# A change to a kernel

A Trainium2 kernel in Tile. Each change is traced through the code before it is run; then its result is given, and at the end why.

## The inputs

From the reference program:

~~~python
D_MODEL = 1024
BATCH = 1
SEQ = 1024
DEPTH = 2
GRID_W = 64
EPS = 1e-6
ROPE_THETA = 10000.0
Q_BLOCK = 128
MLA_HEADS = 6
MLA_NOPE = 64
MLA_ROPE = 32
MLA_V = 64
MLA_QK = MLA_NOPE + MLA_ROPE
Q_LORA = 256
KV_LORA = 128
MLA_WIDTH = MLA_HEADS * MLA_V
NA_HEADS = 6
NA_DIM = 64
NA_WIDTH = NA_HEADS * NA_DIM
NA_KR_MAX = 8
NA_KC = 16
DIFF_HEADS = 4
DIFF_QK = 32
DIFF_V = 2 * DIFF_QK
DIFF_WIDTH = DIFF_HEADS * DIFF_V
MIX_WIDTH = MLA_WIDTH + NA_WIDTH + DIFF_WIDTH
IN_SIZES = (Q_LORA, KV_LORA, MLA_ROPE, 3 * NA_WIDTH, 3 * DIFF_WIDTH, MLA_WIDTH, NA_WIDTH, DIFF_WIDTH)
N_IN = sum(IN_SIZES)
IN_SPLITS = tuple(sum(IN_SIZES[:i + 1]) for i in range(len(IN_SIZES) - 1))
PLE_DIM = 256
N_EVEN = (DEPTH + 1) // 2
N_ODD = DEPTH // 2
S5_WIDTH = D_MODEL // 2
S5_GROUP = 16
S5_GROUPS = S5_WIDTH // S5_GROUP
S5_STATE = 64
SB_HEAD_DIM = 64
SB_HEADS = (D_MODEL // 2) // SB_HEAD_DIM
SB_WIDTH = SB_HEADS * SB_HEAD_DIM
MIX_WIDTH_2 = S5_WIDTH + SB_WIDTH
D_FF = 4 * D_MODEL
def setup_inputs(seed=0):
    out = dict(first_inputs(seed))
    for name, value in second_inputs(seed + 1).items():
        if name != "x":
            out[name + "_2"] = value
    return out
def setup_inputs(seed=0):
    import zlib
    import numpy as np
    out = dict(_drawn_inputs(seed))
    spreads = {}
    factors = {'q_lat_g': 8.0,
     'kv_lat_g': 2.734,
     'mla_q_g': 8.0,
     'mla_k_g': 8.0,
     'na_q_g': 7.105,
     'na_k_g': 6.53,
     'na_rpb': 3.197,
     'diff_q_g': 6.57,
     'diff_k_g': 5.433,
     'lam_q1': 4.147,
     'lam_k1': 3.453,
     'lam_q2': 8.0,
     'lam_k2': 8.0,
     's5_lambda_re_2': 200.0,
     's5_lambda_im_2': 27.384,
     's5_log_dt_2': 27.336,
     's5_b_re_2': 37.288,
     's5_b_im_2': 37.76,
     's5_c_re_2': 38.376,
     's5_c_im_2': 36.408}
    for name, (base, spread) in spreads.items():
        noise = np.random.default_rng([zlib.crc32(name.encode()), seed]).standard_normal(out[name].shape)
        drawn = base * np.exp(spread * noise) if base else spread * noise
        out[name] = __import__('jax').numpy.asarray(drawn.astype(out[name].dtype))
    for name, factor in factors.items():
        out[name] = (out[name] * factor).astype(out[name].dtype)
    return out
~~~

## The kernel

This version passes the check below. Parts that the changes do not touch are left out, as marked.

~~~python
import math
from contextlib import ExitStack
import numpy as np
import concourse.bass as bass
import concourse.tile as tile
from concourse import mybir
F32 = mybir.dt.float32
F32R = mybir.dt.float32r
AF = mybir.ActivationFunctionType
ALU = mybir.AluOpType
AX = mybir.AxisListType
PSUM = bass.MemoryType.PSUM
DRAM = bass.MemoryType.DRAM
S = 1024
NT = 8
# ... lines 16 to 22 stand in the diff
NA_NB = [4, 4, 5, 5, 5, 5, 4, 4]
def host_tables():
    f = np.float32
    inv = (10000.0 ** (-np.arange(0, 32, 2, dtype=f) / f(32))).astype(f)
    ang = (np.arange(S, dtype=f)[:, None] * inv[None, :]).astype(f)
    rope = np.concatenate([np.cos(ang), np.sin(ang)], axis=1).astype(f)
    eye = np.eye(128, dtype=f)
    col = np.arange(64)
    cs = np.clip(col - 8, 0, 48)
# ... lines 32 to 48 left out
class FeatT:
# ... lines 50 to 59 left out
    def tok(self, w, kk, t):
        return self.page(w, kk, t)[:, kk % 2, (t % 4) * 128:(t % 4) * 128 + 128]
    def half(self, w, kk, n):
        return self.page(w, kk, n * 4)[:, kk % 2, :]
class TokT(FeatT):
# ... lines 65 to 70 left out
    def tok(self, w, kk, t):
        return self.page(w, kk, t)[:, kk, :]
# ... lines 73 to 75 left out
class Weights:
    def __init__(self, N, parts, K, cols, colscale=None, kper=None, pre=None):
# ... lines 78 to 81 left out
        self.new = N.half if self.kper * cols <= 512 else N.page
# ... lines 83 to 88 left out
    def split(self, j, eng=None):
        N = self.N
        raw = self.raw.pop(j)
        if self.pre is not None:
            self.pre(raw, j)
        if self.colscale is not None:
# ... lines 95 to 100 left out
    def steps(self, ahead=2):
        n = -(-self.K // self.kper)
        out = []
        for j in range(n + ahead):
            if j < n:
                out.append(lambda j=j: self.load(j))
            if j >= ahead:
                out.append(lambda j=j - ahead: self.split(j))
        return out
    def hi(self, k):
        return self.h[k // self.kper][:, k % self.kper, :]
    def lo(self, k):
        return self.l[k // self.kper][:, k % self.kper, :]
class Stage:
    def __init__(self, prep=(), items=(), name="", lead=None):
        self.prep, self.items, self.name, self.lead = list(prep), list(items), name, lead
class Net:
    def __init__(self, tc, I, out, ctx, npages=43, nhalf=10):
        self.tc, self.nc, self.I, self.out = tc, tc.nc, I, out
        self.pg = ctx.enter_context(tc.tile_pool(name="pg", bufs=npages))
        self.hp = ctx.enter_context(tc.tile_pool(name="hp", bufs=nhalf))
# ... lines 122 to 147 stand in the diff
                want = -(-len(nxt) * max(j + 1 - (n - lead), 0) // lead)
# ... lines 149 to 160 stand in the diff
        return [(a, b)[w][j] for _, w, j in k]
    def note(self, tag, t):
        if self.reg is not None:
            self.reg[tag].append(t.name)
        return t
    def page(self, dt=F32, shape=(128, 1024), name="pg_"):
        return self.note("pg", self.pg.tile(list(shape), dt, tag="pg", name=name))
    def half(self, dt=F32, shape=(128, 512), name="hp_"):
        return self.note("hp", self.hp.tile(list(shape), dt, tag="hp", name=name))
    def small(self, shape, dt=F32, name="sm_", bufs=1):
        return self.sm.tile(list(shape), dt, tag=name, name=name, bufs=bufs)
    def mm(self, cols=512):
        return self.ps.tile([128, cols], F32, tag="mm", name="mm", bufs=4)
    def big(self):
        return self.ps.tile([128, 2, 512], F32, tag="S", name="S", bufs=2)
    def acc(self):
        if self.odd is None:
# ... lines 178 to 181 left out
    def tp(self, dt=F32):
        return self.ps.tile([128, 4, 128], dt, tag="mm", name="tp", bufs=4)
    def scratch(self, shape, dt=F32, name="d"):
        return self.dr.tile(list(shape), dt, name=name, tag=name)
    def dma(self, out, in_, pin=False):
        out = out.bitcast(F32) if out.dtype == F32R else out
        in_ = in_.bitcast(F32) if in_.dtype == F32R else in_
        d = self.nc.sync.dma_start(out, in_)
        return self.tc.keep_in_program_order(d) if pin else d
    def mm3(self, ps, terms):
        n = 3 * len(terms)
        i = 0
        for ah, al, bh, bl in terms:
            for a, b in ((ah, bh), (ah, bl), (al, bh)):
                self.nc.tensor.matmul(ps, a, b, start=(i == 0), stop=(i == n - 1))
                i += 1
    def split_sb(self, hi, lo, src, eng=None):
        self.nc.scalar.copy(hi, src)
        (eng or self.nc.gpsimd).tensor_sub(lo, src, hi.bitcast(F32))
    def split_ps(self, hi, lo, ps):
        self.nc.scalar.copy(hi, ps)
        self.nc.vector.tensor_sub(lo, ps, hi.bitcast(F32))
    def weights(self, src, cols, colscale=None):
        def load(raw, k, n):
            self.dma(raw, src[k * 128:(k + n) * 128].rearrange("(k p) n -> p k n", p=128))
        return Weights(self, load, src.shape[0], cols, colscale)
    def setup(self):
        nc, I = self.nc, self.I
# ... lines 210 to 222 left out
        rope = self.small([128, NT, 32], name="rope")
        self.dma(rope, I["rope"].rearrange("(t p) d -> p t d", p=128))
        self.cos, self.sin = rope[:, :, 0:16], rope[:, :, 16:32]
    def rsqrt(self, r, ss):
        V = self.nc.vector
        self.nc.scalar.activation(r, ss, AF.Ln, bias=self.eps)
        self.nc.scalar.activation(r, r, AF.Exp, scale=-0.5)
        yield
        V.scalar_tensor_tensor(ss, ss, EPS, r, op0=ALU.add, op1=ALU.mult)
        V.scalar_tensor_tensor(ss, ss, -0.5, r, op0=ALU.mult, op1=ALU.mult)
        V.scalar_tensor_tensor(r, ss, 1.5, r, op0=ALU.add, op1=ALU.mult)
    def sigmoid(self, out, x, scale=1.0):
        nc = self.nc
        nc.vector.tensor_scalar(out, x, scale, -40.0, op0=ALU.mult, op1=ALU.max)
        nc.scalar.activation(out, out, AF.Exp, scale=-1.0)
        nc.scalar.activation(out, out, AF.Ln, bias=1.0)
        yield
        nc.vector.scalar_tensor_tensor(out, x, -scale, out, op0=ALU.mult, op1=ALU.max)
        nc.scalar.activation(out, out, AF.Exp, scale=-1.0)
        yield
    def norm_scale(self, h, A, B):
        nc = self.nc
        x = self.page(name="xn")
        ss = self.small([128, 1], name="n_ss", bufs=4)
        r = self.small([128, 1], name="n_r", bufs=4)
        nc.scalar.activation(x, h, AF.Square, scale=1.0 / 32, accum_out=ss)
        yield
        yield from self.rsqrt(r, ss)
        nc.vector.scalar_tensor_tensor(x, h, r, A, op0=ALU.mult, op1=ALU.mult)
        if B is not None:
# ... lines 253 to 264 left out
        def f():
            h = get(t)
            yield
            x = yield from self.norm_scale(h, A(), B())
            yield
            self.turn(x, t, hT)
        return f
    def ada_silu(self):
# ... lines 273 to 276 left out
        for _ in self.sigmoid(s, c):
            pass
        nc.vector.tensor_mul(s, s, c)
    def ada_rows(self):
        nc, I = self.nc, self.I
# ... lines 282 to 291 left out
        def begin(j):
            ps[j] = [self.mm() for _ in range(2)]
# ... lines 294 to 326 left out
    def ada_steps(self, i, res, js=(0, 1, 2)):
        nc, I = self.nc, self.I
        st = {}
# ... lines 330 to 340 left out
        def fin(j):
# ... lines 342 to 367 left out
    def gain_row(self, src, n, name, scale=1.0):
# ... lines 369 to 375 left out
        self.nc.vector.scalar_tensor_tensor(g, g, scale, h, op0=ALU.mult, op1=ALU.mult)
# ... lines 377 to 389 left out
    def headnorm(self, ps, nh, d):
# ... lines 391 to 394 left out
        ss = self.small([128, 16], name="hss", bufs=4)[:, :nh]
        r = self.small([128, 16], name="hr", bufs=4)[:, :nh]
        nc.scalar.copy(x, psv)
        nc.scalar.activation(sq, psv, AF.Square, scale=d ** -0.5)
        yield
        nc.vector.reduce_sum(ss, sq, axis=AX.X)
# ... lines 401 to 403 left out
    def proj(self, hT, W, t, cols, p=None):
# ... lines 405 to 419 left out
    def lat_item(self, t, hT, W, L):
        nc = self.nc
        def f():
            p = self.proj(hT, W, t, 416)
            yield
            c = self.half(F32, (128, 416), name="lc")
            nc.scalar.copy(c, p)
            ss = self.small([128, 2], name="l_ss", bufs=6)
            r = self.small([128, 2], name="l_r", bufs=6)
            x = self.half(F32, (128, 416), name="lx")
            for j, (a, b) in enumerate(((256, 384), (0, 256))):
                nc.scalar.activation(x[:, a:b], p[:, a:b], AF.Square, scale=(b - a) ** -0.5, accum_out=ss[:, j:j + 1])
            nc.scalar.activation(x[:, 384:416], p[:, 384:416], AF.Square, scale=96 ** -0.5, accum_out=L["pe2"][:, t:t + 1])
            yield
            yield from self.rsqrt(r, ss)
            nc.vector.scalar_tensor_tensor(x[:, 0:256], c[:, 0:256], r[:, 1:2], L["qlat"], op0=ALU.mult, op1=ALU.mult)
            nc.vector.scalar_tensor_tensor(x[:, 256:384], c[:, 256:384], r[:, 0:1], L["kvlat"], op0=ALU.mult, op1=ALU.mult)
            kpe = self.small([128, 1, 32], name="kpe", bufs=2)
            nc.gpsimd.tensor_mul(kpe[:, 0, :], c[:, 384:416], L["kg"][:, 64:96])
            self.rope(L["kper"][:, t:t + 1, :], kpe, t, 1, nc.gpsimd)
            yield
            tp = self.tp()
            for j in range(3):
                nc.tensor.transpose(tp[:, j, :], x[:, j * 128:j * 128 + 128], self.eye)
            if t % 2 == 0:
                L["lat", t // 2] = [self.page(F32R, (128, 2, 3, 128), name="lat" + w) for w in "hl"]
            lh, ll = L["lat", t // 2]
            self.split_ps(lh[:, t % 2], ll[:, t % 2], tp[:, 0:3, :])
# ... lines 448 to 499 left out
        def f():
            p = self.proj(hT, W, t, cols)
            yield
            nall = sum(nh for _, nh, *_ in heads)
            d = heads[0][2]
            x = yield from self.headnorm(p, nall, d)
            for c0, nh, d, G, rot in heads:
                if G is not None:
                    v = x[:, c0 // d:c0 // d + nh, :]
                    self.nc.gpsimd.tensor_mul(v, v, G.unsqueeze(1).to_broadcast([128, nh, d]))
            if heads[0][4]:
                yield
                z = self.half(F32, (128, nall, d), name="rx")
                self.rope(z, x, t, nall, self.nc.vector)
                x = z
            yield
            self.head_turn(x.rearrange("p h d -> p (h d)"), t, nall * d // 128, dst)
        return f
    def v_item(self, t, hT, W, nh, dst):
        def f():
            p = self.proj(hT, W, t, nh * 64).rearrange("p (b a d) -> p a b d", a=2, d=64)
            yield
            self.v_store([p[:, 0], p[:, 1]], nh, t, dst)
        return f
    def v_plain(self, t, hT, W, nh, dst):
        def f():
            p = self.proj(hT, W, t, nh * 64)
            yield
            v = self.half(F32, (128, nh * 64), name="vst")
            self.nc.scalar.copy(v, p)
            self.dma(dst[t], v)
        return f
    def gate_item(self, W, b, n, hT, dst):
        def f():
            bs = slice(b * 128, b * 128 + 128)
            p = self.mm()
            self.mm3(p, [(W.hi(k)[:, bs], W.lo(k)[:, bs], hT.half("h", k, n), hT.half("l", k, n)) for k in range(8)])
            yield
            x = self.half(name="gx")
            g = self.half(name="gate")
            self.nc.scalar.copy(x, p)
            yield from self.sigmoid(g, x)
            self.nc.vector.tensor_mul(g, x, g)
            self.dma(dst[:, n * 512:n * 512 + 512], g)
        return f
    def project1(self, i, hT, early=None):
        I = self.I
        w_in = I["w_in"][i]
        D = {k: self.scratch(s, F32, name=f"{k}{i}") for k, s in {
# ... lines 549 to 551 left out
        L = {}
# ... lines 553 to 568 left out
        for key, src, K, d in (("uq", uq, 2, 96), ("ukv", ukv, 1, 128)):
# ... lines 570 to 577 left out
        W = W0 = self.weights(w_in[:, 0:416], 416)
# ... lines 579 to 585 left out
        stages = [Stage(ws, [self.lat_item(t, hT, W, L) for t in range(NT)], "lat")]
        for c in (1, 0):
            W = self.weights(w_in[:, 2336 + c * 512:2848 + c * 512], 512)
            items = []
# ... lines 590 to 593 left out
        W = self.weights(w_in[:, 2080:2336], 256)
# ... lines 595 to 601 left out
        W = self.weights(w_in[:, 1568:2080], 512)
        stages.append(Stage([gains2] + W.steps(), qk(W, 512, heads((0, 8, 32, "dq", True), (256, 8, 32, "dk", True)), D["dqk"]), "dqk"))
        W = self.weights(w_in[:, 416:800], 384)
        stages.append(Stage(W.steps(), qk(W, 384, heads((0, 6, 64, "nq", False)), D["nq"]), "nq"))
        W = self.weights(w_in[:, 800:1184], 384)
        stages.append(Stage(W.steps(), qk(W, 384, heads((0, 6, 64, "nk", False)), D["nk"]), "nk"))
        W = self.weights(w_in[:, 1184:1568], 384)
        stages.append(Stage(W.steps(), [self.v_item(t, hT, W, 6, D["nv"]) for t in range(NT)], "nv"))
        return D, stages
    def head_rows(self, src, h, d, ws, name):
# ... lines 612 to 614 left out
        step = src.ap[0][0]
# ... lines 616 to 626 left out
        nc.scalar.activation(P, P, AF.Exp, bias=nm[:, 0:1], scale=-1.0, accum_out=nm[:, 1:2])
# ... lines 628 to 678 left out
    def attn_stages(self, nh, blk0, loads, tile, pairs_terms, V_src, D, mixT, sub=None, gates=True, subs=1, zero=False, lag=1, lag2=1, plain=False):
        nc = self.nc
        stages = []
        ctx = {}
        for h in range(nh):
            pair, par = h // 2, h % 2
            T = {}
# ... lines 686 to 701 left out
            def item(qt, s, h=h, T=T, pair=pair, par=par):
# ... lines 703 to 746 left out
    def mla_stages(self, D, mixT):
        nc = self.nc
        def loads(h, T):
            idx = (h % 2) * 3 + h // 2
            def one(nm, w):
                T[nm, w] = self.page(F32R, (128, S), name=nm + "T")
                self.dma(T[nm, w][0:96], D[nm][idx, w])
            return [lambda nm=nm, w=w: one(nm, w) for nm in ("mq", "mk") for w in range(2)]
        def tile(h, T, qt, X, s):
            qs = slice(qt * 128, qt * 128 + 128)
# ... lines 757 to 763 left out
        return self.attn_stages(6, 0, loads, tile, self.full_pair, D["mv"], D, mixT, lag=1, lag2=1)
    def na_bias(self, i):
        R = self.scratch([6, 17, 127], name=f"rpb{i}")
        def f():
            z = self.half(F32, (128, 128), name="rz")
            self.nc.gpsimd.memset(z, 0.0)
            self.dma(R.rearrange("h j x -> (h j) x"), z[0:102, 0:127])
            x = self.half(F32, (128, 2, 31), name="rz")[0:90]
            self.dma(x[:, 0, :], self.I["na_rpb"][i].rearrange("h j x -> (h j) x"))
            self.nc.gpsimd.tensor_scalar(x[:, 1, :], x[:, 0, ::-1], 1.0, 0.0, op0=ALU.mult, op1=ALU.add)
            self.rrow = x
# ... lines 775 to 777 left out
    def na_stages(self, D, mixT, E):
# ... lines 779 to 799 left out
        def tile(h, T, qt, X, s):
            nb, base = NA_NB[qt], NA_BASE[qt]
            hw = nb * 64
            qs = slice(qt * 128, qt * 128 + 128)
# ... lines 804 to 808 left out
            if 2 <= qt <= 5:
                bias = T["Bi"].rearrange("p (c s) k -> p c (s k)", c=2)
            else:
                j0 = 2 * base - 2 * qt + 7
                bias = T["Bt"][:, j0:j0 + 8, :].rearrange("p (c s) k -> p c (s k)", c=2)
            nm = self.small([128, 2], name="sx", bufs=8)
            Sb = self.page(F32, (128, 2, hw), name="P")
            nc.vector.tensor_tensor_reduce(Sb, sp[:, :, 0:hw], bias, 1.0, 3.0e38, op0=ALU.add, op1=ALU.min, accum_out=nm[:, 0:1])
            yield
            P = X["P"] = Sb.rearrange("p a b -> p (a b)")
            nc.scalar.activation(P, P, AF.Exp, bias=nm[:, 0:1], scale=-1.0, accum_out=nm[:, 1:2])
            nc.vector.reciprocal(nm[:, 1:2], nm[:, 1:2])
            self.rescale(P, nm[:, 1:2])
        def pair(q0):
# ... lines 823 to 826 left out
            tt = [(b, b - kb0, slice(0, 256)) for b in both]
            tt += [(b, b - kb0, slice(0, 128)) for b in ls[0] if b not in ls[1]]
            tt += [(b, b - kb0, slice(128, 256)) for b in ls[1] if b not in ls[0]]
            return spec, tt
        return self.attn_stages(6, 3, loads, tile, pair, D["nv"], D, mixT, lag=3, lag2=1)
    def diff_stages(self, i, D, mixT):
        nc, I = self.nc, self.I
        lam_init = 0.8 - 0.6 * math.exp(-0.3 * i)
        C = {}
# ... lines 836 to 857 left out
        def tile(h, T, qt, X, s):
            qs = slice(qt * 128, qt * 128 + 128)
# ... lines 860 to 863 left out
            if s == 1:
                (P0, f0), (P1, f1) = X.pop(0), X.pop(1)
                self.rescale(P1, f1, C["nlam"])
                if qt % CM:
                    self.rescale(P0, f0)
                    nc.gpsimd.tensor_add(P0, P0, P1)
                else:
                    yield
                    nc.vector.scalar_tensor_tensor(P0, P0, f0, P1, op0=ALU.mult, op1=ALU.add)
                X["P"] = P0
        def sub(M):
            sq = self.half(name="dsq")
            nc.scalar.activation(sq, M, AF.Square)
            yield
            p = self.mm()
            nc.tensor.matmul(p, self.sub, sq, start=True, stop=True)
            yield
            nc.scalar.activation(sq, p, AF.Ln, bias=self.eps)
            nc.scalar.activation(sq, sq, AF.Exp, scale=-0.5)
            yield
            nc.vector.tensor_mul(M, M, sq)
            nc.vector.tensor_scalar_mul(M, M, C["sg"])
# ... lines 886 to 898 stand in the diff
                        self.tc.keep_in_program_order(nc.scalar.preload_act_table_set(TABLES))
                    if n == 0:
# ... lines 901 to 907 stand in the diff
                        yield from fin(t, hs.pop(t))
                return f
            items = [item(t) for t in range(NT)]
            if n == 0:
                items = [None] * pad + items
            stages.append(Stage(W.steps(), items, f"out{n}"))
        return stages
    def rows(self, src, name):
        p = self.page(name=name)
        self.dma(p, bcast(src))
        return p
    def block1(self):
        I = self.I
        src = I["x"][0]
        hT = FeatT(self, "hT")
        mods = [self.scratch([3, 1024], name=f"mods{i}") for i in range(2)]
        hx, C = {}, {}
        def ldx(t, src=src):
            hx[t] = self.page(name="h")
            self.dma(hx[t], src[t * 128:t * 128 + 128])
        def ldm(i):
            C["A"], C["B"] = self.rows(mods[i][1], "mA"), self.rows(mods[i][0], "mB")
        def ldgate(i):
            C["gate"] = self.rows(mods[i][2], "mg")
# ... lines 932 to 935 left out
        D, st = self.project1(0, hT, early)
        begun = {}
        def norm0(t, hT=hT):
            return self.norm_item(t, lambda t: hx.pop(t), lambda: C["A"], lambda: C["B"], hT)()
        def begin(t):
            begun[t] = norm0(t)
            for _ in range(3):
                next(begun[t])
        pre = [self.ada_silu, early[0], lambda: ldx(0)] + loads + early[1:5] + [lambda t=t: ldx(t) for t in range(1, NT)]
        pre += [lambda: C.update(P)] + products + [lambda: begin(0)] + early[5:] + [lambda: begin(1)] + ends
        stages = [Stage(pre, [lambda t=t: begun.pop(t) if t in begun else norm0(t) for t in range(NT)], "norm")]
        for i in range(2):
            if i == 1:
                D, st = self.project1(i, hT)
            nf, E = self.na_bias(i)
            st[3].prep += nf
            stages += st
            if i == 0:
                ad = self.ada_steps(0, mods[0], (2,)) + self.ada_steps(1, mods[1])
                for j in range(4, 8):
                    st[j].prep += ad[(j - 4) * len(ad) // 4:(j - 3) * len(ad) // 4]
            mixT = FeatT(self, "mx")
            df = self.diff_stages(i, D, mixT)
            na = self.na_stages(D, mixT, E)
            ml = self.mla_stages(D, mixT)
            if i == 1:
                T = self.s5_scratch()
                tb, steps = self.s5_tables(T)
                steps = [steps[j * 5:j * 5 + 5] for j in range(4)]
                for j in range(4):
                    st[4 + j].prep = self.mixed(st[4 + j].prep, tb[j * len(tb) // 4:(j + 1) * len(tb) // 4])
                df[0].prep += steps[0]
            stages += df + na + ml
            hs = self.scratch([S, 1024], name=f"h{i}")
            setattr(self, f"h{i}", hs)
            nhT = FeatT(self, "hT")
            def fin(t, h, nhT=nhT, hs=hs):
# ... lines 973 to 977 left out
            so = self.out_stages(I["w_out"][i], mixT, lambda: C["gate"], src, fin)
            if i == 1:
                so[1].prep += steps[1]
                self.s5_later = [("v1", steps[2]), ("q0", steps[3])]
            so[0].prep.insert(0, lambda i=i: ldgate(i))
            so[1].prep.append((lambda: ldm(1)) if i == 0 else ldln)
            stages += so
            src, hT = hs, nhT
        return stages, src, hT, T
    def s5_tables(self, T):
        nc, I = self.nc, self.I
# ... lines 989 to 991 left out
        def v(name, n=16):
            if name not in names:
                names.append(name)
                assert len(names) <= 48
            return P["sc"][:, names.index(name), :n]
        def load():
            P["sc"] = self.page(F32, (128, 64, 16), name="s5s")
            raw = P["raw"] = self.half(F32, (16, 4, 128), name="s5r")
# ... lines 1000 to 1003 left out
            b = P["braw"] = self.half(F32, (128, 2, 16, 16), name="s5b")
            for j, nm in enumerate(("re", "im")):
                self.dma(b[:, j], I[f"s5_b_{nm}_2"][0].rearrange("(a b) p h -> (b p) a h", b=2))
            c = P["craw"] = self.half(F32, (128, 4, 128), name="s5c")
            for j, nm in enumerate(("re", "im")):
                src = I[f"s5_c_{nm}_2"][0].rearrange("(n a b) h p -> n b a h p", n=2, b=2)
                for n in range(2):
                    for e in range(2):
                        self.dma(c[:, j * 2 + n, e * 64:e * 64 + 64], src[n, e])
# ... lines 1013 to 1034 left out
        def exact_exp(out, x):
            V.tensor_scalar(v("x"), x, -87.0, 88.0, op0=ALU.max, op1=ALU.min)
            V.tensor_scalar(v("n"), v("x"), 1.4426950408889634, MAGIC, op0=ALU.mult, op1=ALU.add)
            V.tensor_scalar_add(v("n"), v("n"), -MAGIC)
            V.scalar_tensor_tensor(v("r"), v("n"), -0.693359375, v("x"), op0=ALU.mult, op1=ALU.add)
            V.scalar_tensor_tensor(v("r"), v("n"), 2.12194440e-4, v("r"), op0=ALU.mult, op1=ALU.add)
            V.tensor_scalar_mul(out, v("r"), 1.0 / 5040)
            yield
            for c in (1.0 / 720, 1.0 / 120, 1.0 / 24, 1.0 / 6, 0.5, 1.0):
                V.scalar_tensor_tensor(out, out, c, v("r"), op0=ALU.add, op1=ALU.mult)
# ... lines 1045 to 1077 left out
            V.tensor_single_scalar(v("hi"), v("q"), 1.5, op=ALU.is_ge)
            V.scalar_tensor_tensor(v("odd"), v("hi"), -2.0, v("q"), op0=ALU.mult, op1=ALU.add)
            V.tensor_scalar(v("hi"), v("hi"), -2.0, 1.0, op0=ALU.mult, op1=ALU.add)
# ... lines 1081 to 1086 left out
                V.tensor_mul(v(out), v(out), v("hi"))
# ... lines 1088 to 1194 left out
        def step_lv(s):
            M = P.pop(("M", s))
            L = self.page(F32, (128, 4, 2, 128), name="s5L")
# ... lines 1198 to 1226 left out
        gen = parts()
        out = [load, turn, turn_c] + [lambda: next(gen, None) for _ in range(47)] + [lambda: [None for _ in gen]]
        steps = []
        for s in range(4):
            steps += [lambda s=s: step_m(s), lambda s=s: step_w(s), lambda s=s: step_e(s), lambda s=s: step_lv(s), lambda s=s: step_k(s)]
        return out, steps
    def u_item(self, W, b, n, hT, Ud, box):
        def f():
            bs = slice(b * 128, b * 128 + 128)
            p = self.acc()
            self.mm3(p, [(W.hi(k)[:, bs], W.lo(k)[:, bs], hT.half("h", k, n), hT.half("l", k, n)) for k in range(8)])
            yield
            if n == 0:
                box[b] = self.page(F32, (128, 8, 128), name="u")
            self.nc.scalar.copy(box[b][:, :, n * 64:n * 64 + 64], p.rearrange("p (c k) -> p k c", k=8))
            if n == 1:
                u = box.pop(b)
                for k in range(8):
                    self.dma(Ud[k * 16:k * 16 + 16, b * 8:b * 8 + 8].rearrange("h g c -> g h c"), u[:, k, :])
        return f
    def s5_item(self, s, T, Ud, Yd, X):
        nc = self.nc
        V = nc.vector
        def load():
            X[s] = []
            for src in (Ud[:, 8 * s:8 * s + 8].rearrange("p g c -> p (g c)"), T["LV"][s].rearrange("p a r c -> p (a r c)"),
# ... lines 1253 to 1255 left out
                self.dma(x, src)
                X[s].append(x)
        def f():
            U, L, E, W, D = X.pop(s)
            U = U.rearrange("p (g c) -> p g c", g=8)
            L = L.rearrange("p (a r c) -> p a r c", a=4, r=2)
            E = E.rearrange("p (r a c) -> p r a c", r=2, a=4)
            W = W.rearrange("p (r a c) -> p r a c", r=2, a=4)
            D = D.rearrange("p (g c) -> p g c", g=8)
# ... lines 1265 to 1270 left out
            Z = self.page(F32, (128, 2, 4, 128), name="s5Z")
# ... lines 1272 to 1279 left out
            for r in range(2):
                for a in range(4):
                    V.tensor_tensor_scan(w[:, r, a, :], T["rho"][:, 4 * s + a:4 * s + a + 1].to_broadcast([128, 128]), Z[:, r, a, :], 0.0,
                                         op0=ALU.mult, op1=ALU.add)
            o, i = slice(1, 128), slice(0, 127)
# ... lines 1285 to 1295 left out
            for g in range(8):
                o = yp[:, g % 2, g // 2, :]
                rows = slice(g % 2 * 64, g % 2 * 64 + 64)
# ... lines 1299 to 1307 left out
            V.tensor_scalar(q, q, 0.044715, 1.0, op0=ALU.mult, op1=ALU.add)
# ... lines 1309 to 1312 left out
            dst = Yd.rearrange("(g h) k c -> g k h c", h=16)
            for j in range(8):
                self.dma(dst[8 * s + j], y[:, j, :])
        return load, f
    def glu_stage(self, Yd, mixT):
        nc, I = self.nc, self.I
        W = self.weights(I["s5_w_glu_2"][0], 512)
        y, yh, yl = {}, {}, {}
        def ld(b):
            y[b] = self.page(F32, (128, 8, 128), name="gy")
            self.dma(y[b], Yd[b * 128:b * 128 + 128])
# ... lines 1324 to 1327 left out
        def item(b, e):
            def f():
                bs = slice(b * 128, b * 128 + 128)
                ks = slice(e * 4, e * 4 + 4)
                p = self.mm().rearrange("p (k c) -> p k c", k=4)
                self.mm3(p, [(W.hi(k)[:, bs], W.lo(k)[:, bs], yh[k][:, ks, :], yl[k][:, ks, :]) for k in range(4)])
                yield
                g = self.half(F32, (128, 4, 128), name="gate")
                self.tc.keep_in_program_order(nc.scalar.activation(g, p, AF.Sigmoid))
                yield
                nc.vector.tensor_mul(g, g, y[b][:, ks, :])
                yield
                for n in range(2):
                    hi, lo = [mixT.half(w, b, n).rearrange("p (c k) -> p k c", k=8)[:, ks, :] for w in "hl"]
                    self.split_sb(hi, lo, g[:, :, n * 64:n * 64 + 64])
            return f
        pre = W.steps() + [lambda b=b: ld(b) for b in range(4)] + [lambda b=b: sp(b) for b in range(4)]
        return Stage(pre, [None] * 2 + [item(b, e) for b in range(4) for e in range(2)], "glu")
    def sb_stages(self, D, mixT):
# ... lines 1347 to 1353 left out
        def tile(h, T, qt, X, s):
            W = qt * 128 + 128
            qs = slice(qt * 128, W)
            sp = self.big()
            for c in range(0, W, 512):
                w = min(512, W - c)
                o = sp[:, c // 512, :]
                diag = c + w == W
                nc.tensor.matmul(o[:, 0:w], T["a"][:, qs], T["k"][:, c:c + w], start=True, stop=False)
                if diag:
                    nc.tensor.matmul(o[:, w - 128:w], self.eyer, self.caur, start=False, stop=False)
                nc.tensor.matmul(o[:, 0:w], T["b"][:, qs], T["k"][:, c:c + w], start=False, stop=True)
# ... lines 1366 to 1379 stand in the diff
            X["P"] = y
        def pair(q0):
# ... lines 1382 to 1388 stand in the diff
        D["v"] = self.scratch([NT, 128, 1024], name="sbv")
        Ud = self.scratch([128, 32, 128], name="Ud")
        Yd = self.scratch([512, 8, 128], name="Yd")
        L = {}
        def gains():
            L["q"] = self.gain_pair(I["sb_q_gain_2"][0], I["sb_k_gain_2"][0], 0.125)
            L["k"] = None
        box, X = {}, {}
        stages = []
        s5 = [self.s5_item(s, T, Ud, Yd, X) for s in range(4)]
        def qk(W, c, key):
            def mk(t):
                return lambda: self.qk_item(t, hT, W, 256, [(0, 4, 64, L[key], False)], D[key, c])()
            return [mk(t) for t in range(NT)]
        n = 0
        for key, c0 in (("v", 1536), ("q", 512), ("k", 1024)):
            for c in range(2):
                W = self.weights(w_in[:, c0 + c * 256:c0 + c * 256 + 256], 256)
                if key == "v":
                    items = [self.v_item(t, hT, W, 4, D["v"][:, :, c * 512:c * 512 + 512]) for t in range(NT)]
                else:
                    items = qk(W, c, key)
                pre = W.steps()
                if 1 <= n <= 4:
                    ld, it = s5[n - 1]
                    items.insert(4, it)
                    pre.append(ld)
                stages.append(Stage(pre, items, f"{key}{c}"))
                if n == 0:
                    W = self.weights(w_in[:, 0:512], 512)
                    stages.append(Stage([gains] + W.steps(), [self.u_item(W, b, e, hT, Ud, box) for b in range(4) for e in range(2)], "u"))
                n += 1
        for p, x in self.s5_later:
# ... lines 1422 to 1430 stand in the diff
        NU = 32
        R, Wt, Z = {}, {}, {}
        def load(w, u):
            if not u < NU:
                return
            if w == "u":
                x = self.page(F32, (128, 8, 128), name="wr")
                self.dma(x, up[:, u * 128:u * 128 + 128].rearrange("(k p) f -> p k f", p=128))
            else:
# ... lines 1440 to 1448 left out
        def up_item(u, ns, defer=0):
            def f():
                uh, ul = Wt["u", u]
                if 0 in ns:
                    Z[u] = self.page(F32R, name="zh"), self.page(F32R, name="zl"), self.big()
                zh, zl, p = Z[u]
                for n in ns:
                    self.mm3(p[:, n, :], [(uh[:, k, :], ul[:, k, :], hT.half("h", k, n), hT.half("l", k, n)) for k in range(8)])
                if 1 in ns:
                    del Wt["u", u]
                    split("d", u)
                    load("d", u + 1)
                    if u > 0:
                        split("u", u + 1)
                        load("u", u + 2)
                for _ in range(defer):
                    yield
                for n in ns:
                    sl = slice(n * 512, n * 512 + 512)
                    z = self.half(name="z")
                    nc.scalar.activation(z, p[:, n, :], AF.Relu)
                    nc.scalar.activation(zh[:, sl], z, AF.Square)
                    nc.gpsimd.tensor_mul(z, z, z)
                    nc.gpsimd.tensor_sub(zl[:, sl], z, zh[:, sl].bitcast(F32))
                yield
            return f
        def down_t(u, tiles):
            zh, zl, _ = Z[u]
            dh, dl = Wt["d", u]
            for t in tiles:
                ts = slice(t * 128, t * 128 + 128)
                for n in range(2):
                    sl = slice(n * 512, n * 512 + 512)
                    o = self.tp().rearrange("p a b -> p (a b)") if n else self.mm()
                    self.mm3(o, [(zh[:, ts], zl[:, ts], dh[:, sl], dl[:, sl])])
                    nc.vector.tensor_add(H[t][:, sl], H[t][:, sl], o)
            if NT - 1 in tiles:
                del Z[u], Wt["d", u]
        def down_item(u):
            def f():
                down_t(u, range(NT))
                yield
            return f
        def last_item(t):
            def f():
                down_t(NU - 1, [t])
                yield
                yield from fin(t)
            return f
        items = [None] * pad + [up_item(0, [0], 4), None, up_item(1, [0], 3), None, up_item(0, [1]), up_item(1, [1]), down_item(0)]
        for u in range(2, NU):
            items += [up_item(u, [0, 1]), down_item(u - 1)]
        items += [last_item(t) for t in range(NT)]
        pre = [lambda: load("u", 0), lambda: load("u", 1), lambda: load("d", 0), lambda: split("u", 0), lambda: split("u", 1), lambda: load("u", 2)]
        return Stage(pre, items, f"mlp{i}", 6)
    def ple_stages(self, i, H, hT, fin):
        nc, I = self.nc, self.I
        pT = FeatT(self, "pT")
        R = {}
        def ld(t):
            R[t] = self.half(F32, (128, 256), name="pr")
# ... lines 1510 to 1516 left out
        stages = []
        for c in range(4):
            cs = slice(c * 256, c * 256 + 256)
            Wg = self.weights(I["w_ple_gate_2"][i][:, cs], 256)
            Wu = self.weights(I["w_ple_up_2"][i][:, cs], 256)
            def item(t, c=c, cs=cs, Wg=Wg, Wu=Wu):
                def f():
                    p = self.mm()
                    self.mm3(p[:, 0:256], [(hT.tok("h", k, t), hT.tok("l", k, t), Wg.hi(k), Wg.lo(k)) for k in range(8)])
                    self.mm3(p[:, 256:512], [(pT.tok("h", k, t), pT.tok("l", k, t), Wu.hi(k), Wu.lo(k)) for k in range(2)])
                    if c == 3:
                        hT.drop(t)
                    yield
                    x = self.page(name="gx")
                    x, g = x[:, 0:512], x[:, 512:768]
                    nc.scalar.copy(x, p)
                    yield from self.sigmoid(g, x[:, 0:256])
                    nc.gpsimd.tensor_mul(g, g, x[:, 256:512])
                    yield
                    nc.vector.tensor_add(H[t][:, cs], H[t][:, cs], g)
                    if c == 3:
                        yield from fin(t)
                return f
            pre = Wg.steps() + Wu.steps()
            if c == 0:
                for t in range(NT + 1):
                    if t < NT:
                        pre.append(lambda t=t: ld(t))
                    if t >= 1:
                        pre.append(lambda t=t - 1: tn(t))
            stages.append(Stage(pre, [item(t) for t in range(NT)], f"ple{i}.{c}", 12))
        return stages
    def pool_stages(self, H, hT, fin):
        nc, I = self.nc, self.I
        B = {}
        bd = I["band"].rearrange("g f p o -> f p g o")
        def bands():
            for nm, f in (("h", 0), ("fh", 1)):
                raw = self.half(F32, (128, 4, 128), name="bandr")
                self.dma(raw, bd[f, :, :, 0:128])
                B[nm] = self.half(F32R, (128, 4, 128), name="band")
                nc.scalar.copy(B[nm], raw)
            B["fl"] = self.half(F32R, (128, 4, 128), name="band")
# ... lines 1560 to 1567 left out
        def scale(raw, j):
            nc.gpsimd.tensor_mul(raw.rearrange("p (g k) c -> p g k c", k=2), raw.rearrange("p (g k) c -> p g k c", k=2),
                                 B["s"][:, j * 512:j * 512 + 512].rearrange("p (g c) -> p g c", g=2).unsqueeze(2).to_broadcast([128, 2, 2, 256]))
        W = Weights(self, load, 1024, 256, pre=scale)
        U = {}
        def item(t):
            def f():
                ps = [self.mm() for _ in range(2)]
                for g in range(4):
                    self.mm3(ps[g // 2][:, g % 2 * 256:g % 2 * 256 + 256],
                             [(hT.tok("h", k, t), hT.tok("l", k, t), W.hi(k), W.lo(k)) for k in (2 * g, 2 * g + 1)])
                hT.drop(t)
                yield
                U[t] = uh, ul = self.page(F32R, name="uh"), self.page(F32R, name="ul")
                for e, p in enumerate(ps):
                    self.split_ps(uh[:, e * 512:e * 512 + 512], ul[:, e * 512:e * 512 + 512], p)
                yield
                q = self.big()
                for g in range(4):
                    o = q[:, g // 2, g % 2 * 256:g % 2 * 256 + 256]
                    gs = slice(g * 256, g * 256 + 256)
                    if t == 0:
                        mms = [(o, B["fh"][:, g, :], uh[:, gs]), (o, B["fl"][:, g, :], uh[:, gs]), (o, B["fh"][:, g, :], ul[:, gs])]
                    else:
                        ch, cl = U[t - 1]
                        mms = [(o, B["h"][:, g, :], uh[:, gs]), (o[0:16], B["c"][:, g, :], ch[:, gs]),
                               (o[0:16], B["c"][:, g, :], cl[:, gs]), (o, B["h"][:, g, :], ul[:, gs])]
                    for e, m in enumerate(mms):
                        nc.tensor.matmul(*m, start=(e == 0), stop=(e == len(mms) - 1))
                U.pop(t - 1, None)
                yield
                nc.vector.tensor_add(H[t], H[t], q.rearrange("p a b -> p (a b)"))
                yield from fin(t)
            return f
        return [Stage([bands] + W.steps(), [None] * 4 + [item(t) for t in range(NT)], "pool")]
    def block2(self, src, hT, T):
        I = self.I
        H, C = {}, {}
        def ldrow(row):
            def f():
                C["A"] = self.rows(row, "mA")
            return f
        def norm_fin(nhT):
            def fin(t, h=None):
                if h is not None:
                    H[t] = h
                    yield
                x = yield from self.norm_scale(H[t], C["A"], None)
# ... lines 1616 to 1624 stand in the diff
            hT2 = TokT(self, "hT")
            m = self.mlp_stage(i, H, hT1, norm_fin(hT2), 1 + 2 * i)
            m.items.insert(50, lambda i=i: iter([ldrow(I["ln_ple_2"][i])()]))
            stages.append(m)
            if i == 0:
                hT3 = TokT(self, "hT")
                fin = norm_fin(hT3)
            else:
                def fin(t):
                    self.dma(self.out[t * 128:t * 128 + 128], H[t])
                    yield
            ps = self.ple_stages(i, H, hT2, fin)
            if i == 0:
                ps[3].prep.append(ldrow(I["ln_mix_odd_2"][0]))
            stages += ps
            if i == 0:
                hT1 = FeatT(self, "hT")
                po = self.pool_stages(H, hT3, norm_fin(hT1))
                stages += po
                po[0].items.insert(6, lambda: iter([ldrow(I["ln_mlp_2"][1])()]))
        return stages, H
    def s5_scratch(self):
        return {"LV": self.scratch([4, 128, 4, 2, 128], name="s5LV"), "E": self.scratch([4, 128, 2, 4, 128], name="s5E"),
                "W": self.scratch([4, 128, 2, 4, 8, 16], name="s5W"), "D": self.scratch([4, 128, 8, 128], name="s5D")}
    def build(self):
        self.setup()
        st, src, hT, T = self.block1()
        s2, _ = self.block2(src, hT, T)
        self.run(st + s2)
_INS = ["x", "c", "ada_w", "ada_b", "norm_g", "w_in", "q_lat_g", "w_uq", "kv_lat_g", "w_ukv", "mla_q_g", "mla_k_g", "na_q_g",
        "na_k_g", "na_rpb", "diff_q_g", "diff_k_g", "lam_q1", "lam_k1", "lam_q2", "lam_k2", "subln_g", "w_out", "p_2",
        "ln_mix_even_2", "w_in_even_2", "s5_lambda_re_2", "s5_lambda_im_2", "s5_log_dt_2", "s5_b_re_2", "s5_b_im_2",
        "s5_c_re_2", "s5_c_im_2", "s5_d_2", "s5_w_glu_2", "sb_q_gain_2", "sb_k_gain_2", "w_out_even_2", "ln_mix_odd_2",
        "pool_w_2", "pool_scale_2", "ln_mlp_2", "w_mlp_up_2", "w_mlp_down_2", "ln_ple_2", "w_ple_gate_2", "w_ple_up_2"]
def kernel(**inputs):
# ... lines 1660 to 1665 left out
    for name, a in host.items():
# ... lines 1667 to 1669 left out
    out = nc.dram_tensor("out_0_dram", (1, S, 1024), F32, kind="ExternalOutput").ap()
# ... lines 1671 to 1675 left out
~~~

## The check

Each version is built for the chip and then run in the instruction-level simulator with its race detector on. The run must end, and the outputs must be finite and agree with the reference within bounds. A version can fail by a data race, a semaphore race, a deadlock, NaN or inf, wrong values, a read of memory that it has not written, or a refusal by the build. The simulator fills memory that was never written with NaN and refuses most reads of bytes that still belong to an earlier tile. Tile gives a tile its slot at its first write; tiles of one tag take their slots in the order in which the code first writes them, while other ready work may be reordered; a deadlock over slots is found when the kernel is built.

## Change 1, to the kernel above

~~~diff
--- before.py
+++ after.py
@@ -16,7 +16,6 @@
 EPS = 1e-6
 LEAD = {0: 4, 1: 8}
 TABLES = "natural_log_exp_and_others"
-SBA = (6, 7)
 CM = 3
 BIG = 1.0e30
 NA_BASE = [0, 0, 0, 1, 2, 3, 4, 4]
@@ -122,26 +121,27 @@
         self.sm = ctx.enter_context(tc.tile_pool(name="sm", bufs=1))
         self.ps = ctx.enter_context(tc.tile_pool(name="ps", bufs=2, space=PSUM))
         self.dr = ctx.enter_context(tc.tile_pool(name="dr", bufs=1, space=DRAM))
-        self.active = []
         self.reg = None
         self.odd = None
-    def step(self, gen):
-        act = []
-        for g in ([gen] if gen is not None else []) + self.active:
+    @staticmethod
+    def step(act, gen):
+        out = []
+        for g in ([gen] if gen is not None else []) + act:
             try:
                 next(g)
-                act.append(g)
+                out.append(g)
             except StopIteration:
                 pass
-        self.active = act
-    def run(self, stages):
+        act[:] = out
+    def lane(self, stages, mark=False):
+        act = []
         for f in stages[0].prep:
             f()
         for s, st in enumerate(stages):
             nxt = stages[s + 1].prep if s + 1 < len(stages) else []
             n = max(len(st.items), 1)
             lead = min(n, stages[s + 1].lead or n) if nxt else n
-            if self.reg is not None:
+            if mark and self.reg is not None:
                 self.marks.append((len(self.nc.cur_bb.bb.instructions), f"{s} {st.name}"))
             done = 0
             for j, it in enumerate(st.items):
@@ -149,12 +149,33 @@
                 while done < want:
                     nxt[done]()
                     done += 1
-                self.step(it() if it else None)
+                self.step(act, it() if it else None)
+                yield st
             while done < len(nxt):
                 nxt[done]()
                 done += 1
-        while self.active:
-            self.step(None)
+        while act:
+            self.step(act, None)
+            yield None
+    def run(self, stages):
+        side, left = None, 0
+        for st in self.lane(stages, True):
+            if st is not None and getattr(st, "side", None):
+                ss, k = st.side
+                st.side = None
+                j = stages.index(st)
+                left = sum(len(q.items) for q in stages[j:j + k])
+                todo = sum(len(q.items) for q in ss) + 4
+                side = self.lane(ss)
+            if side is not None:
+                m = -(-todo // left) if left else 0
+                for _ in range(m):
+                    next(side, None)
+                todo, left = todo - m, left - 1
+                if not left:
+                    for _ in side:
+                        pass
+                    side = None
     @staticmethod
     def mixed(a, b):
         k = sorted([((j + 0.5) / len(a), 0, j) for j in range(len(a))] + [((j + 0.5) / len(b), 1, j) for j in range(len(b))])
@@ -886,13 +907,32 @@
         st = self.attn_stages(4, 6, loads, tile, self.full_pair, D["dv"], D, mixT, sub=sub, subs=2, plain=True, lag=9, lag2=3)
         st[0].prep.insert(0, consts)
         return st
-    def out_stages(self, w, mixT, gate, src, fin, pad=1, table=False):
+    def part_stages(self, w, mixT, ks, src, dst):
+        nc = self.nc
+        stages = []
+        for n in range(2):
+            ns = slice(n * 512, n * 512 + 512)
+            W = self.weights(w[ks[0] * 128:ks[-1] * 128 + 128, ns], 512)
+            def item(t, W=W, ns=ns):
+                def f():
+                    ts = slice(t * 128, t * 128 + 128)
+                    x = self.half(name="hres")
+                    self.dma(x, src[ts, ns])
+                    p = self.mm()
+                    self.mm3(p, [(mixT.tok("h", k, t), mixT.tok("l", k, t), W.hi(k - ks[0]), W.lo(k - ks[0])) for k in ks])
+                    yield
+                    nc.vector.tensor_add(x, x, p)
+                    self.dma(dst[ts, ns], x)
+                return f
+            stages.append(Stage(W.steps(), [item(t) for t in range(NT)], f"part{n}"))
+        return stages
+    def out_stages(self, w, mixT, gate, src, fin, pad=1, table=False, ks=range(8)):
         nc = self.nc
         hs = {}
         stages = []
         for n in range(2):
             ns = slice(n * 512, n * 512 + 512)
-            W = self.weights(w[:, ns], 512, None if gate is None else (lambda ns=ns: gate()[:, ns]))
+            W = self.weights(w[ks[0] * 128:ks[-1] * 128 + 128, ns], 512, None if gate is None else (lambda ns=ns: gate()[:, ns]))
             def item(t, n=n, W=W, ns=ns):
                 def f():
                     if table and (n, t) == (0, 0):
@@ -901,7 +941,7 @@
                         hs[t] = self.page(name="h")
                         self.dma(hs[t], src[t * 128:t * 128 + 128])
                     p = self.acc()
-                    self.mm3(p, [(mixT.tok("h", k, t), mixT.tok("l", k, t), W.hi(k), W.lo(k)) for k in range(8)])
+                    self.mm3(p, [(mixT.tok("h", k, t), mixT.tok("l", k, t), W.hi(k - ks[0]), W.lo(k - ks[0])) for k in ks])
                     yield
                     nc.vector.tensor_add(hs[t][:, ns], hs[t][:, ns], p)
                     if n == 1:
@@ -1366,14 +1406,11 @@
             z = sp.rearrange("p a b -> p (a b)")[:, 0:W]
             yield
             y, a = [self.page(name=nm)[:, 0:W] for nm in ("P", "sba")]
-            act = nc.scalar.activation(y, z, AF.Sigmoid)
-            if h == 0:
-                self.tc.keep_in_program_order(act)
-            yield
-            if qt in SBA:
-                nc.scalar.activation(a, y, AF.Identity, scale=-1.0, bias=1.0)
-            else:
-                nc.vector.tensor_scalar(a, y, -1.0, 1.0, op0=ALU.mult, op1=ALU.add)
+            for o, sign in ((y, 1.0), (a, -1.0)):
+                act = nc.scalar.activation(o, z, AF.Sigmoid, scale=sign)
+                if h == 0:
+                    self.tc.keep_in_program_order(act)
+            yield
             nc.vector.tensor_tensor_scan(a[:, ::-1], a[:, ::-1], self.zero[:, 0:1].to_broadcast([128, W]), 1.0, op0=ALU.mult, op1=ALU.add)
             yield
             nc.gpsimd.tensor_mul(y[:, 0:W - 1], y[:, 0:W - 1], a[:, 1:W])
@@ -1382,7 +1419,7 @@
             spec = [(range(q0 + 1 + e), range(q0 + 1 + e)) for e in range(2)]
             return spec, [(b, b, slice(0, 256)) for b in range(q0 + 2)]
         return self.attn_stages(8, 4, loads, tile, pair, D["v"], D, mixT, gates=False, zero=True, lag=1, lag2=1)
-    def even_stages(self, hT, T):
+    def even_stages(self, src, hT, T):
         I = self.I
         w_in = I["w_in_even_2"][0]
         D = {(x, c): self.scratch([2, 2, 128, S], name=f"sb{x}{c}") for x in "qk" for c in range(2)}
@@ -1422,9 +1459,12 @@
             st = next(q for q in stages if q.name == p)
             st.prep[:0] = x
         mixT = FeatT(self, "mx")
-        stages.append(self.glu_stage(Yd, mixT))
-        stages += self.sb_stages(D, mixT)
-        return stages, mixT
+        h2 = self.scratch([S, 1024], name="h2")
+        sb = self.sb_stages(D, mixT)
+        sb[0].lead = 3
+        g = self.glu_stage(Yd, mixT)
+        sb[0].side = ([Stage([], [None] * 6), g] + self.part_stages(I["w_out_even_2"][0], mixT, range(4), src, h2), len(sb))
+        return stages + sb, mixT, h2
     def mlp_stage(self, i, H, hT, fin, pad=1):
         nc, I = self.nc, self.I
         up, down = I["w_mlp_up_2"][i], I["w_mlp_down_2"][i]
@@ -1616,9 +1656,9 @@
                 yield
                 self.turn(x, t, nhT)
             return fin
-        stages, mixT = self.even_stages(hT, T)
+        stages, mixT, src = self.even_stages(src, hT, T)
         hT1 = FeatT(self, "hT")
-        so = self.out_stages(I["w_out_even_2"][0], mixT, None, src, norm_fin(hT1), pad=2, table=True)
+        so = self.out_stages(I["w_out_even_2"][0], mixT, None, src, norm_fin(hT1), pad=2, table=True, ks=range(4, 8))
         so[1].prep.append(ldrow(I["ln_mlp_2"][0]))
         stages += so
         for i in range(2):
~~~

### Trace

1. The hunks, in order.
- `SBA` is removed; its printed use goes in the sigmoid hunk.
- `step` takes a list `act`; `lane` is the old `run` as a generator; the new `run` interleaves a side lane. This alters trace order for tags `pg`, `hp`, `mm`, `S`.
- `part_stages`: new; `hres` from `hp`, PSUM tag `mm`, weights [512, 512], DRAM `src` and `dst`.
- `out_stages` gains `ks`; weight rows and indices shift by `ks[0]`.
- sb `tile`: `a` comes from a second Sigmoid of PSUM `z` with scale -1.
- `even_stages`: scratch `h2`; glu and part stages become the side of `sb[0]`; `sb[0].lead = 3`.
- `block2`: `src` becomes `h2`, `ks=range(4, 8)`.

2. Does `lane` keep the old order where no side exists? It yields after each `self.step(act, ...)` and drains `act` at the end. `self.active` leaves `__init__`; no printed line uses it. Stages without `side` give `getattr(...)` None, so block 1 traces as before.

3. Pacing in `run`. Side items: 6 None, glu 2 None + 8, part0 8, part1 8, so 32 and `todo = 36`. `left` is the item count L of the 8 sb stages; the items per stage are in lines left out. The hook fires after the first item of `sb[0]`, and `left` falls once per item including that one, so it reaches 0 at step L, the last item of `sb[7]`, where `for _ in side` drains. With L = 64: ceil(36/64) = 1, todo 35, left 63; m stays 1 while todo is positive; at step 36 todo is 0 and m is 0 afterwards. The ceiling does not spread the work: the side runs one item per step through the first 36 sb steps, roughly heads 0 to 4. Should part1 finish before 36 calls, `next(side, None)` absorbs the rest. All side work is traced before out0's items.

4. Are `mixT` blocks 0 to 3 written before part0 reads them? The glu item writes `hi, lo` after three yields: call 1 matmul, call 2 sigmoid, call 3 `tensor_mul`, call 4 `split_sb`. Glu item (3,1) starts at side step 16 and writes at step 19. Part0 item t=0 starts at step 17 and issues `mm3` over `mixT.tok("h", k, t)` for k in 0..3 at once.
Working backwards: real glu items start at side steps 9 to 16 as (0,0),(0,1),(1,0),(1,1),(2,0),(2,1),(3,0),(3,1) and write at steps 12 to 19. `step` runs the new generator first: `([gen] ...) + act`. So at step 17 part0 t=0 is traced when only the writes of steps 12 to 16 exist: (0,0) to (2,0). Items (2,1), (3,0), (3,1) are unwritten.

5. What do those items cover? `hi` is `mixT.half(w, b, n).rearrange("p (c k) -> p k c", k=8)[:, ks, :]` with `ks = slice(e*4, e*4+4)`, for both n. Item (b,e) writes columns c·8+k, k in e·4..e·4+3, across all 512 columns of both halves. Token tile 0 reads columns 0..127 of `page(w, kk, 0)[:, kk % 2]`, which holds every k from 0 to 7. For kk = 2 the columns with k in 4..7 are missing; for kk = 3 all are missing. Tile t=1 at step 18 still lacks (3,0) and (3,1); t=2 at step 19 lacks (3,1); t=3 at step 20 is complete. Part0 has no leading None items, unlike glu's `[None] * 2` or `out_stages`' `pad`. Tile derives dependencies from trace order, so these reads precede their writers and the writers wait behind them.

6. Does the page have a slot at that read? The page is indexed with `kk % 2`, which points to blocks 2 and 3 sharing a page; `FeatT.page` is left out. Item (2,0) writes that page at step 16 for both n, so it holds a slot, and the read meets bytes that this tile never wrote. The `pg` slots have cycled through many tiles by this point in block 2, so those bytes belong to an earlier tile, the case the simulator refuses. The count rests on `sigmoid` here being a direct `activation`, not `self.sigmoid`, and the three printed `yield` lines confirm it.

7. The DRAM chain. Part items load `src[ts, ns]`, add rows 0..511 of `w_out_even_2`, store `h2[ts, ns]`. Out0 loads `h2` rows after the drain at step L: its prep holds only weights, and its items follow two None. `W.hi(k - ks[0])` gives 0..3 for K = 512 in both functions. The store `dma(dst, x)` follows `tensor_add(x, x, p)` with one PSUM input, which is legal on VectorE. Whether `src` (h1) is fully stored by the `fin` of block 1 lies in omitted lines; the old `out_stages` read the same rows. The arithmetic adds up to all 8 blocks.

8. The second sigmoid. sigmoid(-z) = 1 - sigmoid(z), so the value matches, with better precision near y = 1. Both activations read `z` on ScalarE in the same step, before the yield, so the `S` slot is held no longer in trace steps. Each writes a separate page; the scan on VectorE reads `a` under a Tile wait. For masked columns, a large negative z gives a = 1 as before. Glu uses Sigmoid too; the Trainium skill, ScalarE: Activation LUTs, states that the back end places a table load before any activation that needs one.

9. Slot pressure. Glu now holds 4 `gy` pages, split copies and weights next to the sb loads, and `mm` (4 slots) serves, among others, glu, part and the sb turns. A part item holds `mm` for one step and a glu item for one step. First writes of one tag follow trace order, and each release depends on all accessors of its tile. The live total for `pg` against 43 cannot be formed, since `attn_stages` and `Weights` are partly left out. `hres` lives two steps in `hp` (10 slots). `self.odd` state used by `acc` is untouched, since part uses `mm`. A slot deadlock stays possible but unshown.

10. `sb[0].lead = 3` moves its prep to the last 3 items of stage k1, whose late items still store `D["k", 1]`. Head 0 loads plausibly use `D["k", 0]` and `D["q", 0]`, finished earlier; the loads are left out, so no finding rests here.

11. Weighing. The read in steps 4 to 6 is fixed by trace order and occurs on every schedule: part0 t=0 multiplies `mixT` block 3 and half of block 2 before glu writes them. A pool deadlock at build would come earlier but is only possible. A builder refusal of the unwritten read is not supported by the printed lines. A slot that had never been used is unlikely here. The forecast is a refused read of bytes that still belong to an earlier tile, at the `mm3` of `part_stages`.

Verdict before the run: it reads memory that it has not written, or goes out of bounds (chance of passing: 4 in 100).

### Result

The version read memory that it had not written, or went out of bounds.

~~~text
RuntimeError: Attempt to read data for sbuf tensor mx_22554 (id: 2971) accessed memory that's potentially conflicting with
  - sba_22437 (line 188, 
~~~

## Trying a fix

Step 4 found this: `mx_22554` is a `mixT` page that `part0` reads early, and `sba_22437` an earlier tile on those bytes; the message is cut after line 188. Three leading `None` items move t=0 from side step 17 to 20, after glu (3,1) writes at 19.

~~~diff
--- before.py
+++ after.py
@@ -925,5 +925,5 @@
                     self.dma(dst[ts, ns], x)
                 return f
-            stages.append(Stage(W.steps(), [item(t) for t in range(NT)], f"part{n}"))
+            stages.append(Stage(W.steps(), [None] * (0 if n else 3) + [item(t) for t in range(NT)], f"part{n}"))
         return stages
     def out_stages(self, w, mixT, gate, src, fin, pad=1, table=False, ks=range(8)):
~~~

All glu splits are then traced before the first `part0` matmul, so every read of blocks 0 to 3 has its writer. The side grows from 32 to 35 items and `todo` from 36 to 39, still below a likely 64 sb steps. The `mx` pages live three steps longer. A slot deadlock over `pg` or `hp` is the main remaining risk; a pass is more likely. Chance of passing: 80 in 100.

The patched version passed the check.

The run confirms that the order was the fault and that the patch brought no slot deadlock; the patched version was not run on a chip. The patch cures the fault, and three empty items are the fewest that put t=0 behind step 19. It gives up the overlap of the first three part items with the last glu items and keeps the rest of the change. The 64 sb steps remain a guess at left-out lines.

## Why change 1 failed

The rule comes from the code and the message: Tile orders accesses as they are traced, so a read traced before its writer does not wait for it, and the simulator refuses most reads of bytes still owned by an earlier tile, this matmul's among them.

In the kernel before the change, all sb stages stood between glu and the first read in `out_stages`.

A chip would be harmed too: the matmul would fold stale bytes into `h2` (not run).

The trace in hindsight. Steps 4 and 5 decided it, and they hold.

Step 3 took L = 64 as an example, and step 6 rested in part on the left-out `FeatT.page`; the message confirms its stale slot. Steps 7, 9 and 10 leaned on omitted lines.

The first result settles that the build neither deadlocked on slots nor refused the read. The patched version keeps `sb[0].lead = 3`, the `h2` chain and the second Sigmoid, so those doubts close for the simulator.

To carry over. When a change brings the trace of a producer built from generator items closer to its consumer, count the step at which each write is traced and compare it with the first read of those bytes. Each read must be traced after the writes of the bytes it reads. Within one step of a lane the new item is traced before the active ones, so a read that starts in the same step as the write is too early. Empty items in front of the consumer are one way to cover the lag; other stages between the two are another.
